# Reschedule of the prefix modulation and of the background w_ada accumulation among the streamed weight tiles

A Trainium2 kernel in raw Bass, reviewed for correctness before it was run.

## The reference

~~~python
import jax
import jax.numpy as jnp
from jax import lax
import numpy as np
D_MODEL = 2048
BATCH = 1
SEQ = 256
DEPTH = 1
GRID_W = 64
CTX_LEN = 256
HEAD_DIM = 128
N_Q_HEADS = 16
N_KV_HEADS = 4
Q_PER_KV = N_Q_HEADS // N_KV_HEADS
ATTN_WIDTH = N_Q_HEADS * HEAD_DIM
KV_WIDTH = N_KV_HEADS * HEAD_DIM
N_FOURIER_GROUPS = 4
FOURIER_GROUP_DIM = 256
FOURIER_WIDTH = N_FOURIER_GROUPS * FOURIER_GROUP_DIM
N_BRANCHES = 2
Q_END = ATTN_WIDTH
K_END = Q_END + KV_WIDTH
V_END = K_END + KV_WIDTH
F_END = V_END + FOURIER_WIDTH
IN_WIDTH = F_END + N_BRANCHES * D_MODEL
D_FF = 4 * D_MODEL
N_MOD = 6
Q_BLOCK = 128
ROPE_THETA = 10000.0
ROPE_AXIS_PAIRS = HEAD_DIM // 4
EPS = 1e-6
kernel_name = 'hybrid_gqa_fnet_adaln_prefix_block'
def rmsnorm(x, g):
    xf = x.astype(jnp.float32)
    xf = xf * lax.rsqrt(jnp.mean(xf * xf, axis=-1, keepdims=True) + EPS)
    return (xf * g.astype(jnp.float32)).astype(x.dtype)
def modulate(h, shift, scale):
    return h * (1 + scale) + shift
def axial_rope_tables(rows):
    inv = 1.0 / (ROPE_THETA ** (jnp.arange(ROPE_AXIS_PAIRS, dtype=jnp.float32) / ROPE_AXIS_PAIRS))
    row_ang = jnp.arange(rows, dtype=jnp.float32)[:, None] * inv
    col_ang = jnp.arange(GRID_W, dtype=jnp.float32)[:, None] * inv
    ang = jnp.concatenate([
        jnp.broadcast_to(row_ang[:, None, :], (rows, GRID_W, ROPE_AXIS_PAIRS)),
        jnp.broadcast_to(col_ang[None, :, :], (rows, GRID_W, ROPE_AXIS_PAIRS))], axis=-1)
    ang = ang.reshape(rows * GRID_W, 2 * ROPE_AXIS_PAIRS)
    return jnp.cos(ang), jnp.sin(ang)
def apply_rope(x, cos, sin):
    xf = x.astype(jnp.float32).reshape(x.shape[:-1] + (HEAD_DIM // 2, 2))
    x1, x2 = xf[..., 0], xf[..., 1]
    c = cos[None, :, None, :]
    s = sin[None, :, None, :]
    out = jnp.stack([x1 * c - x2 * s, x1 * s + x2 * c], axis=-1)
    return out.reshape(x.shape).astype(x.dtype)
def heads(t, n_heads):
    return t.reshape(t.shape[0], t.shape[1], n_heads, HEAD_DIM)
def block_attention(q, k, v):
    b, n = q.shape[0], q.shape[1]
    nblk = n // Q_BLOCK
    qb = q.reshape(b, nblk, Q_BLOCK, N_KV_HEADS, Q_PER_KV, HEAD_DIM).transpose(1, 0, 2, 3, 4, 5)
    scale = HEAD_DIM ** -0.5
    def one_block(q_blk):
        s = jnp.einsum('bqhgd,bkhd->bhgqk', q_blk, k).astype(jnp.float32) * scale
        p = jax.nn.softmax(s, axis=-1).astype(v.dtype)
        return jnp.einsum('bhgqk,bkhd->bqhgd', p, v)
    o = lax.map(one_block, qb)
    return o.transpose(1, 0, 2, 3, 4, 5).reshape(b, n, ATTN_WIDTH)
def fourier_mix(u):
    b, n = u.shape[0], u.shape[1]
    ug = u.astype(jnp.float32).reshape(b, n, N_FOURIER_GROUPS, FOURIER_GROUP_DIM)
    f = jnp.fft.fft2(ug, axes=(1, 3), norm='ortho').real
    return f.reshape(b, n, FOURIER_WIDTH).astype(u.dtype)
def merge_branches(attn_o, four_in, gate_logits, w_attn_o, w_fourier, w_out):
    a = attn_o @ w_attn_o
    f = fourier_mix(four_in) @ w_fourier
    g_a, g_f = jnp.split(gate_logits, N_BRANCHES, axis=-1)
    return (jax.nn.sigmoid(g_a) * a + jax.nn.sigmoid(g_f) * f) @ w_out
def sq_relu_mlp(h, w1, w2):
    return jnp.square(jax.nn.relu(h @ w1)) @ w2
def setup_inputs(seed: int = 0) -> dict:
    key = jax.random.key(seed)
    ks = jax.random.split(key, 17)
    def nrm(k, shape, scale):
        return jax.random.normal(k, shape, dtype=jnp.float32) * scale
    return {
        'x': nrm(ks[0], (BATCH, SEQ, D_MODEL), 1.0),
        'c': nrm(ks[1], (BATCH, D_MODEL), 1.0),
        'ctx': nrm(ks[2], (BATCH, CTX_LEN, D_MODEL), 1.0),
        'c_ctx': nrm(ks[3], (D_MODEL,), 1.0),
        'w_ada': nrm(ks[4], (DEPTH, D_MODEL, N_MOD * D_MODEL), 0.5 * D_MODEL ** -0.5),
        'b_ada': nrm(ks[5], (DEPTH, N_MOD * D_MODEL), 0.02),
        'norm1_g': 1.0 + nrm(ks[6], (DEPTH, D_MODEL), 0.02),
        'w_in': nrm(ks[7], (DEPTH, D_MODEL, IN_WIDTH), D_MODEL ** -0.5),
        'q_norm_g': 1.0 + nrm(ks[8], (DEPTH, HEAD_DIM), 0.02),
        'k_norm_g': 1.0 + nrm(ks[9], (DEPTH, HEAD_DIM), 0.02),
        'w_attn_o': nrm(ks[10], (DEPTH, ATTN_WIDTH, D_MODEL), ATTN_WIDTH ** -0.5),
        'w_fourier': nrm(ks[11], (DEPTH, FOURIER_WIDTH, D_MODEL), FOURIER_WIDTH ** -0.5),
        'w_out': nrm(ks[12], (DEPTH, D_MODEL, D_MODEL), D_MODEL ** -0.5),
        'norm2_g': 1.0 + nrm(ks[13], (DEPTH, D_MODEL), 0.02),
        'w1': nrm(ks[14], (DEPTH, D_MODEL, D_FF), D_MODEL ** -0.5),
        'w2': nrm(ks[15], (DEPTH, D_FF, D_MODEL), D_FF ** -0.5),
        'final_norm_g': 1.0 + nrm(ks[16], (D_MODEL,), 0.02),
    }
def reference(x, c, ctx, c_ctx, w_ada, b_ada, norm1_g, w_in, q_norm_g, k_norm_g,
              w_attn_o, w_fourier, w_out, norm2_g, w1, w2, final_norm_g):
    n_lat = x.shape[1]
    ROWS = n_lat // GRID_W
    cos, sin = axial_rope_tables(ROWS)
    xc = ctx
    for l in range(DEPTH):
        need_ctx_out = l < DEPTH - 1
        w_in_l = w_in[l]
        mod = jax.nn.silu(c) @ w_ada[l] + b_ada[l]
        mod_c = jax.nn.silu(c_ctx) @ w_ada[l] + b_ada[l]
        sh1, sc1, g1, sh2, sc2, g2 = jnp.split(mod[:, None, :], N_MOD, axis=-1)
        csh1, csc1, cg1, csh2, csc2, cg2 = jnp.split(mod_c, N_MOD, axis=-1)
        h = modulate(rmsnorm(x, norm1_g[l]), sh1, sc1)
        hc = modulate(rmsnorm(xc, norm1_g[l]), csh1, csc1)
        p = h @ w_in_l
        q = apply_rope(rmsnorm(heads(p[..., :Q_END], N_Q_HEADS), q_norm_g[l]), cos, sin)
        k = apply_rope(rmsnorm(heads(p[..., Q_END:K_END], N_KV_HEADS), k_norm_g[l]), cos, sin)
        v = heads(p[..., K_END:V_END], N_KV_HEADS)
        kc = rmsnorm(heads(hc @ w_in_l[:, Q_END:K_END], N_KV_HEADS), k_norm_g[l])
        vc = heads(hc @ w_in_l[:, K_END:V_END], N_KV_HEADS)
        k_all = jnp.concatenate([k, kc], axis=1)
        v_all = jnp.concatenate([v, vc], axis=1)
        o = block_attention(q, k_all, v_all)
        y = merge_branches(o, p[..., V_END:F_END], p[..., F_END:], w_attn_o[l], w_fourier[l], w_out[l])
        if need_ctx_out:
            qc = rmsnorm(heads(hc @ w_in_l[:, :Q_END], N_Q_HEADS), q_norm_g[l])
            pcr = hc @ w_in_l[:, V_END:]
            oc = block_attention(qc, kc, vc)
            yc = merge_branches(oc, pcr[..., :FOURIER_WIDTH], pcr[..., FOURIER_WIDTH:],
                                w_attn_o[l], w_fourier[l], w_out[l])
            xc = xc + cg1 * yc
            hc2 = modulate(rmsnorm(xc, norm2_g[l]), csh2, csc2)
            xc = xc + cg2 * sq_relu_mlp(hc2, w1[l], w2[l])
        x = x + g1 * y
        h2 = modulate(rmsnorm(x, norm2_g[l]), sh2, sc2)
        x = x + g2 * sq_relu_mlp(h2, w1[l], w2[l])
    return rmsnorm(x, final_norm_g)
_drawn_inputs = setup_inputs
def setup_inputs(seed=0):
    import zlib
    import numpy as np
    out = dict(_drawn_inputs(seed))
    spreads = {}
    factors = {'ctx': 6.324,
     'norm1_g': 8.0,
     'q_norm_g': 8.0,
     'k_norm_g': 8.0,
     'norm2_g': 5.904,
     'final_norm_g': 2.914}
    for name, (base, spread) in spreads.items():
        noise = np.random.default_rng([zlib.crc32(name.encode()), seed]).standard_normal(out[name].shape)
        drawn = base * np.exp(spread * noise) if base else spread * noise
        out[name] = jnp.asarray(drawn.astype(out[name].dtype))
    for name, factor in factors.items():
        out[name] = (out[name] * factor).astype(out[name].dtype)
    return out
~~~

## The kernel before

This version passed the check below.

Parts that the change does not touch are left out, as marked.

~~~python
from contextlib import ExitStack
import numpy as np
import concourse.bass as bass
from concourse import mybir
F32 = mybir.dt.float32
F32R = mybir.dt.float32r
ALU = mybir.AluOpType
ACT = mybir.ActivationFunctionType
AX = mybir.AxisListType
P = 128
D = 2048
T = 256
TB = T // P
KT = D // P
HD = 128
NH = 16
NKV = 4
QPK = NH // NKV
DFF = 4 * D
FW = 1024
FG = 256
NC = 1024
HC = 512
EPS = 1e-6
SCALE = HD ** -0.5
K0, V0, FO0, GA0, GF0 = 2048, 2560, 3072, 4096, 6144
RAW = 8
SPL = 4
AHEAD = 2
CHUNKS = [("K", 8), ("V", 8), ("F", 16), ("Q0", 16), ("Q1", 16), ("GA0", 16), ("GA1", 16),
          ("GF0", 16), ("GF1", 16), ("A0", 16), ("B0", 8), ("A1", 16), ("B1", 8), ("O0", 16), ("O1", 16)]
CI = {name: i for i, (name, _) in enumerate(CHUNKS)}
MODS = ["S0", "C0", "S1", "C1"]
MOD_BANKS = {"S0": (0, 1), "C0": (2, 3), "S1": (4, 7), "C1": (4, 7)}
K_AMONG = {("S1", 9): 1, ("S1", 15): 1}
TILES, _k = [], 0
for _name in MODS:
    for _n in range(KT):
        TILES.append((_name, _n))
        for _ in range(K_AMONG.get((_name, _n), 0)):
            TILES.append(("K", _k))
            _k += 1
MODS_END = len(TILES)
for _name, _n in CHUNKS:
    TILES += [(_name, k) for k in range(_k if _name == "K" else 0, _n)]
LAST = {name: m for m, (name, _) in enumerate(TILES)}
FIRST = {name: TILES.index((name, 0)) for name in LAST}
M1 = len(TILES)
N1 = DFF // NC
M2 = M1 + N1 * KT
N2 = DFF // P * (D // NC)
CI1 = len(CHUNKS)
ADA_COLS = [6, 7, 8, 9, 4, 5, 10, 11]
STREAM = []
ADA_AT = {}
ADA_END = {}
_units, _n = 0.0, 0
for _m, (_name, _k) in enumerate(TILES):
    STREAM.append(("M", _m, 0))
    _units += 0.0 if _m < MODS_END else 2.0 if _name in "KV" else 1.0
    ADA_AT[_m] = []
    while _n < 128 and _n < _units * 0.6:
        ADA_AT[_m].append(_n)
        STREAM.append(("A", _n // KT, _n % KT))
        if _n % KT == KT - 1:
            ADA_END[_m] = _n // KT
        _n += 1
assert _n == 128
S1 = len(STREAM)
STREAM_AT = {("M", m): i for i, (kind, m, _) in enumerate(STREAM) if kind == "M"}
SQX = {8 + 2 * n: n for n in range(4)}
XN = {16 + n: n for n in range(4)}
TAB_K = 21
MOD_COLS = {LAST[name] + (2 if p < 3 else 1): p for p, name in enumerate(MODS)}
XTR = {22 + 2 * n: (("x", "c")[n % 2], n // 2) for n in range(16)}
FOUR1 = {FIRST["Q0"] + 1 + d: d for d in range(8)}
FOUR2 = {FIRST["Q0"] + 9 + g: g for g in range(4)}
KTR = {FIRST["V"] + 6 + t: t for t in range(4)}
ROPE_Q = {FIRST[f"Q{c}"] + 17 + g: (c, g) for c in range(2) for g in range(4)}
QTR = {FIRST[f"Q{c}"] + 19 + g: (c, g) for c in range(2) for g in range(4)}
UNITS = NH * TB
SLOT0 = FIRST["Q1"] + 8
SLOTS = {SLOT0 + 2 * u: u for u in range(UNITS + 3)}
OH = {SLOT0 + 2 * UNITS + 1 + g: g for g in range(4)}
OL = {SLOT0 + 2 * (UNITS + 2) + g: g for g in range(4)}
MTR = {FIRST["B0"] + 10 + g: (0, g) for g in range(4)} | {FIRST["O0"] + 1 + g: (1, g) for g in range(4)}
XS_NOW = 3
G1_LOAD, G2_LOAD, X_LOAD = FIRST["Q0"] + 24, FIRST["A0"] + 4, FIRST["A1"] + 20
ADA_SUM = {m + 1: jc for m, jc in ADA_END.items()}
ADA_SUM = {min(m, M1 - 1): jc for m, jc in ADA_SUM.items()}
MISC = [("vec", 0)]
for _m in range(M1):
    if _m in MOD_COLS:
        MISC.append(("mod", MOD_COLS[_m]))
    if _m in XTR:
        MISC.append(XTR[_m])
    if _m in ADA_SUM:
        MISC += [("ada", ADA_SUM[_m], h) for h in range(1 if ADA_SUM[_m] < 4 else 2)]
    if _m in KTR:
        MISC.append(("k", KTR[_m]))
    if _m in FOUR1:
        MISC.append(("four1", FOUR1[_m]))
    if _m in FOUR2:
        MISC.append(("four2", FOUR2[_m]))
    if _m in QTR:
        MISC.append(("q", QTR[_m]))
    if _m in MTR:
        MISC.append(("m", MTR[_m]))
MISC += [("xs", g) for g in range(8)]
MISC_AT, _uses = {}, {4: 0, 5: 0, 6: 0, 7: 0}
_busy_from = next(i for i, k in enumerate(MISC) if k == ("q", (0, 3))) + 1
_busy_to = next(i for i, k in enumerate(MISC) if k == ("m", (0, 0)))
_turn = 0
for _i, _key in enumerate(MISC):
    if _key[0] in ("vec", "mod", "x", "c"):
        _b = (5, 6)[_i % 2]
    elif _busy_from <= _i < _busy_to:
        _b = 5
    else:
        _b = (5, 6, 7)[_turn % 3]
        _turn += 1
    MISC_AT[_key] = (_b, _uses[_b])
    _uses[_b] += 1
HI = [("f", g) for g in range(4)] + [("o", g) for g in range(4)]
HI += [("m", k) for k in MTR.values()] + [("xs", k) for k in range(KT)]
HI_AT = {key: i + 1 for i, key in enumerate(HI)}
def block_program(nc, x, c, ctx_, c_ctx, w_ada, b_ada, norm1_g, w_in, q_norm_g, k_norm_g,
                  w_attn_o, w_fourier, w_out, norm2_g, w1, w2, final_norm_g,
                  identity, dft, rope_c, rope_s, out):
    with ExitStack() as stack:
        base = (nc.sbuf_base + 63) // 64 * 64
        where = {}
        at = base
        for region, size in [("raw", RAW * NC * 4 // 1024), ("wh", 16), ("wl", 16), ("acc", 8), ("h", 32), ("x", 16), ("c", 32),
                             ("q", 16), ("kv", 16), ("f", 16), ("p", 8), ("g1", 8)]:
            where[region] = at
# ... lines 137 to 231 left out
        bank = [stack.enter_context(nc.psum_tensor(f"bank{i}", [P, HC], F32)) for i in range(8)]
        def sem(name):
            return stack.enter_context(nc.semaphore(name))
# ... lines 235 to 303 left out
        def wait_bank(eng, ci, last, b):
            if b < 3:
                eng.wait_ge(bank_full, 3 * ci + b + 1)
            else:
                eng.wait_ge(gemm_done, last + 1)
        @block.sync
        def _(sp):
            def slot_free(s):
# ... lines 312 to 314 left out
                if kind == "M":
                    sp.wait_ge(wl_done, a + 1)
                else:
                    sp.wait_ge(mac_step, a * KT + k + 1)
            def tile_source(m):
                name, k = TILES[m]
                r = slice(k * P, (k + 1) * P)
                if name in MODS:
                    chunk = "SC".index(name[0]) * 2 + int(name[1])
                    return w_ada[r, chunk * NC:(chunk + 1) * NC]
                if name in "KV":
                    col = K0 if name == "K" else V0
                    return w_in[2 * k * P:2 * (k + 1) * P, col:col + HC].rearrange("(t p) n -> p t n", p=P)
                col0 = {"F": FO0, "Q0": 0, "Q1": NC, "GA0": GA0, "GA1": GA0 + NC, "GF0": GF0, "GF1": GF0 + NC}
# ... lines 329 to 332 left out
            for s, (kind, a, k) in enumerate(STREAM):
                if kind == "M" and a == G1_LOAD:
                    b, n = MISC_AT["four2", 3]
                    sp.wait_ge(misc_full[b], n + 1)
                    sp.dma_start(g1row[:], b_ada[2 * D:3 * D].partition_broadcast(P)).then_inc(g1_in, 16)
                if kind == "M" and a == G2_LOAD:
                    sp.wait_ge(pv_done, UNITS)
                    sp.dma_start(g2row[:], b_ada[5 * D:6 * D].partition_broadcast(P)).then_inc(g2_in, 16)
                if kind == "M" and a == X_LOAD:
                    sp.wait_ge(gemm_done, LAST["A1"] + 1)
                    sp.dma_start(x1[:], x.rearrange("(b p) n -> p b n", p=P)).then_inc(xr_in, 16)
                slot_free(s)
                if kind == "M":
                    src = tile_source(a)
                else:
                    src = w_ada[k * P:(k + 1) * P, ADA_COLS[a] * NC:(ADA_COLS[a] + 1) * NC]
                dst = raw[:, s % RAW, :]
                if kind == "M" and TILES[a][0] in "KV":
                    dst = dst.rearrange("p (t n) -> p t n", t=2)
                sp.dma_start(dst, src).then_inc(raw_full[s % RAW], 16)
            def load_w1(i, k):
                s = S1 + k
                if isinstance(i, int) and i == 0 and k < RAW:
                    slot_free(s)
                else:
                    sp.wait_ge(wl_done, i * KT + (M1 + k - RAW + 1))
                sp.dma_start(raw[:, s % RAW, :], w1[k * P:(k + 1) * P, bass.ts(i, NC)])\
# ... lines 360 to 409 left out
        def _(act):
# ... lines 411 to 434 left out
            def split_hi(m_wait, slot_wait, s, m, n_raw):
# ... lines 436 to 438 left out
                nc.scalar.activation(wh[:, m % SPL, :], raw[:, s % RAW, :], ACT.Copy).then_inc(wh_done, 1)
            def modulate_hi(k):
                act.wait_ge(gain_ready, 1 if k < 4 else 2)
                for src, dst, vv in ((xhT, hT, 0), (chT, cT, 1)):
                    misc_wait_freed(act, (("x", "c")[vv], k))
# ... lines 444 to 458 left out
            def post(m):
                name, k = TILES[m]
                if m in SQX:
                    n = SQX[m]
# ... lines 463 to 466 left out
                    nc.scalar.activation(junk_x[:], t[:, n % 2, :], ACT.Square, accum_out=ssx[:, n:n + 1])\
                        .then_inc(sqx_ready, 1)
                if name in MODS and k == KT - 1:
                    p = MODS.index(name)
                    act.wait_ge(gemm_done, m + 1)
                    if p:
# ... lines 473 to 533 left out
                if m in SLOTS:
                    u = SLOTS[m]
                    if u < UNITS:
                        h, t = divmod(u, TB)
                        col = 8 * t + h % 8
                        act.wait_ge(nb_ready, u + 1)
                        if u >= 2:
                            act.wait_ge(pt_full, u - 1)
                        nc.scalar.activation(probs[:, u % 2, :], bank[4][:], ACT.Exp, bias=nb[:, u:u + 1],
                                             scale=qs[:, h // 8, col:col + 1], accum_out=rsum[:, u:u + 1])\
                            .then_inc(exp_done, 1)
                    if 2 <= u < UNITS + 2:
                        w = u - 2
                        act.wait_ge(pt_full, w + 1)
                        if w >= 2:
                            act.wait_ge(pv_done, w - 1)
                        nc.scalar.activation(probsT[:, w % 2, :, :].rearrange("p k q -> p (k q)"), bank[6][:], ACT.Copy)\
                            .then_inc(pt_ready, 1)
                    if 3 <= u:
                        w = u - 3
                        h, t = divmod(w, TB)
                        act.wait_ge(pv_done, w + 1)
                        nc.scalar.activation(oT[:, h, t * P:(t + 1) * P], bank[7][:, 0:P], ACT.Copy)\
                            .then_inc(o_ready, 1)
                for ch in range(2):
                    if m == LAST[f"GA{ch}"]:
                        if ch == 0:
                            misc_wait_full(act, ("q", (1, 3)))
                        evacuate(f"GA{ch}", ACT.Tanh, cut(gateA, ch * NC), scale=0.5)
                    if m == LAST[f"GF{ch}"]:
                        evacuate(f"GF{ch}", ACT.Tanh, cut(gateF, ch * NC), scale=0.5)
                if m in OH:
                    g = OH[m]
                    act.wait_ge(s_done, UNITS)
                    act.wait_ge(o_ready, 8 * (g + 1))
                    nc.scalar.activation(oS[0][:, 4 * g:4 * g + 4, :], oT[:, 4 * g:4 * g + 4, :], ACT.Copy)\
                        .then_inc(hi_done, 1)
                if m in MTR:
                    ch, g = MTR[m]
                    b = misc_wait_full(act, ("m", (ch, g)))
                    f = 8 * ch + 2 * g
                    nc.scalar.activation(mT[0][:, f:f + 2, :].rearrange("p f t -> p (f t)"), b[:], ACT.Copy, scale=0.5)\
                        .then_inc(hi_done, 1)
                for ch in range(2):
                    if m == LAST[f"O{ch}"]:
                        for b in range(4):
                            n = 4 * ch + b
                            act.wait_ge(x1_ready, n + 1)
                            if n:
                                act.wait_ge(sq1_ready, n)
                            nc.scalar.activation(junk_1[:, b, :], cut(x1, ch * NC)(b), ACT.Square,
                                                 accum_out=ss1[:, b % 2, 2 * ch + b // 2:2 * ch + b // 2 + 1])\
                                .then_inc(sq1_ready, 1)
            def modulate2_hi(g):
                b = misc_wait_full(act, ("xs", g))
                for j in range(2):
                    f = 2 * g + j
                    nc.scalar.activation(h2T[0][:, f, :], b[:, j * T:(j + 1) * T], ACT.Identity,
                                         bias=mods2[:, 0, f:f + 1], scale=gain2[:, f:f + 1]).then_inc(hi_done, 1)
            for m, (name, k) in enumerate(TILES):
                if name == "K":
                    modulate_hi(k)
                s = STREAM_AT["M", m]
                split_hi(m, m - SPL + 1 if m >= SPL else None, s, m, 16 * (s // RAW + 1))
                if m >= AHEAD:
                    post(m - AHEAD)
            def hi_1(i, k):
                s = S1 + k
                split_hi(None, i * KT + (M1 + k - SPL + 1), s, k, i * (16 * KT // RAW) + 16 * (s // RAW + 1))
            def hidden(i, g):
                act.wait_ge(hT_full, i * 4 + (g + 1))
                nc.scalar.activation(hid[:, bass.ds(i * 8 + 2 * g, 2), :], bank[4 + g][:].rearrange("p (f t) -> p f t", f=2),
                                     ACT.Square).then_inc(hid_ready, 1)
            for k in range(KT):
                hi_1(0, k)
                if k < AHEAD:
                    post(M1 - AHEAD + k)
                if k == AHEAD - 1:
                    for g in range(XS_NOW):
                        modulate2_hi(g)
                if AHEAD <= k and XS_NOW + k - AHEAD < 8:
                    modulate2_hi(XS_NOW + k - AHEAD)
            with nc.scalar.Fori(1, N1) as i:
                for k in range(KT):
                    hi_1(i, k)
                    if 3 <= k < 7:
                        hidden(i - 1, k - 3)
            def hi_2(g, j):
                s = S1 + j
                if j % 4 == 0:
                    q = j // 4
                    if not (isinstance(g, int) and g == 0):
                        act.wait_ge(gemm_done, g * 8 + (M2 + j - 4))
                    nc.scalar.activation(hidS[0][:, q, :, :], hid[:, bass.ds(g * 4 + 2 * q, 2), :], ACT.Copy)\
                        .then_inc(hs_hi, 1)
                split_hi(None, g * 8 + (M2 + j - SPL + 1), s, j,
                         g * (16 * 8 // RAW) + 16 * ((s + (M2 - M1)) // RAW + 1))
            for j in range(8):
                hi_2(0, j)
                if j == 1:
                    for g in range(4):
                        hidden(N1 - 1, g)
            with nc.scalar.Fori(1, N2 // 8) as g:
                for j in range(8):
                    hi_2(g, j)
            for b in range(8):
                n, half, t = b // 4, b // 2 % 2, b % 2
                act.wait_ge(x2_ready, b + 1)
                if b:
                    act.wait_ge(sq2_ready, b)
                nc.scalar.activation(junk_2[:, b, :], x1[:, t, n * NC + half * HC:n * NC + (half + 1) * HC], ACT.Square,
                                     accum_out=ss2[:, t, 2 * n + half:2 * n + half + 1]).then_inc(sq2_ready, 1)
        @block.vector
        def _(dve):
            steps = [0]
            def then(ins):
                steps[0] += 1
                ins.then_inc(dve_step, 1)
                dve.wait_ge(dve_step, steps[0])
            dve.wait_ge(tanh_ready, 1)
            then(nc.vector.tensor_scalar(th[:], th[:], 1.0, 0.5, ALU.add, ALU.mult))
            nc.vector.tensor_tensor(cc[:].rearrange("p k v -> p v k"), th[:],
# ... lines 656 to 668 left out
            def mod_columns(p):
# ... lines 670 to 679 left out
                if kind == 1:
# ... lines 681 to 686 left out
                    ins.then_inc(gain_ready, 1)
            def modulate_lo(k):
                for vv, (src, dst) in enumerate(((xhT, hT), (chT, cT))):
                    n = 2 * k + vv
                    misc_wait_freed(dve, (("x", "c")[vv], k))
                    dve.wait_ge(gain_ready, 1 if k < 4 else 2)
                    if n >= 2:
                        dve.wait_ge(h_lo, n - 1)
# ... lines 695 to 706 left out
            def mac(j):
                jc, k = divmod(j, KT)
                s = STREAM.index(("A", jc, k))
                dve.wait_ge(raw_full[s % RAW], 16 * (s // RAW + 1))
                if k == 0:
                    if jc == 0:
                        dve.wait_ge(gemm_done, MODS_END)
                        misc_wait_full(dve, ("mod", 3))
                    if jc >= 2:
                        misc_wait_full(dve, ("ada", jc - 2, 0 if jc < 6 else 1))
                    nc.vector.tensor_scalar(acc[:, jc % 2, :], raw[:, s % RAW, :], cc[:, k, 0:1], None, ALU.mult)\
                        .then_inc(mac_step, 1)
                else:
                    dve.wait_ge(mac_step, j)
                    nc.vector.scalar_tensor_tensor(acc[:, jc % 2, :], raw[:, s % RAW, :], cc[:, k, 0:1], acc[:, jc % 2, :],
# ... lines 722 to 735 left out
            def post(m):
# ... lines 737 to 742 left out
                if m == TAB_K:
                    dve.wait_ge(rope_in, 64)
                    rope_tables(1)
                if m in MOD_COLS and MOD_COLS[m] < 3:
                    mod_columns(MOD_COLS[m])
                if m in ADA_SUM:
                    jc = ADA_SUM[m]
                    if jc < 4:
# ... lines 751 to 756 left out
                        if kind == 1:
                            misc_wait_freed(dve, ("ada", jc, 0))
                            nc.vector.scalar_tensor_tensor(gain2[:, f], mods2[:, 1, f], 1.0,
                                                           cols[:, 48 + 8 * half:56 + 8 * half], ALU.add, ALU.mult)\
                                .then_inc(g_done, 1)
                    else:
                        row, arrived = ((g1row, g1_in), (g2row, g2_in))[(jc - 4) // 2]
                        dve.wait_ge(arrived, 16)
# ... lines 765 to 770 left out
                if 0 <= t < 4:
# ... lines 772 to 775 left out
                    if t < TB:
                        then(rotate(src, dst, t, NKV))
                    else:
                        then(nc.vector.tensor_tensor(d3, s3, gq[:, 1, :].unsqueeze(1).to_broadcast([P, NKV, HD]), ALU.mult))
                    if t == 3:
# ... lines 781 to 816 left out
                            .then_inc(pn_ready, 1)
                if m in OL:
                    g = OL[m]
                    dve.wait_ge(pv_done, UNITS)
                    dve.wait_ge(hi_done, HI_AT["o", g])
                    nc.vector.tensor_tensor(oS[1][:, 4 * g:4 * g + 4, :], oT[:, 4 * g:4 * g + 4, :],
                                            oS[0][:, 4 * g:4 * g + 4, :].bitcast(F32), ALU.subtract).then_inc(ol_done, 1)
                for ch in range(2):
                    if m == LAST[f"A{ch}"]:
                        dve.wait_ge(bank_free, 4 * CI["GF1"] + 4)
                        for b in range(4):
                            wait_bank(dve, CI[f"A{ch}"], m, b)
                            part = cut(gateA, ch * NC)(b)
                            nc.vector.scalar_tensor_tensor(part, part, 1.0, bank[b][:], ALU.add, ALU.mult)\
                                .then_inc(bank_free, 1)
                    if m == LAST[f"B{ch}"]:
                        for b in range(4):
                            wait_bank(dve, CI[f"B{ch}"], m, b)
                            part = cut(gateF, ch * NC)(b)
                            nc.vector.scalar_tensor_tensor(part, part, 1.0, bank[b][:], ALU.add, ALU.mult)\
                                .then_inc(bank_free, 1)
                        for b in range(4):
                            dve.wait_ge(bank_free, 4 * CI[f"B{ch}"] + b + 1)
                            part = cut(gateA, ch * NC)(b)
                            nc.vector.tensor_tensor(part, part, cut(gateF, ch * NC)(b), ALU.add).then_inc(mid_done, 1)
                    if m == LAST[f"O{ch}"]:
                        dve.wait_ge(xr_in, 16)
                        for b in range(4):
                            n = 4 * ch + b
                            wait_bank(dve, CI[f"O{ch}"], m, b)
                            col = ch * NC + b // 2 * HC
                            if ch:
                                dve.wait_ge(x1_ready, b + 1)
                            nc.vector.tensor_tensor(scr[:, b, :], bank[b][:], g1row[:, col:col + HC], ALU.mult)\
                                .then_inc(bank_free, 1)
                            dve.wait_ge(bank_free, 4 * CI[f"O{ch}"] + b + 1)
                            part = cut(x1, ch * NC)(b)
                            nc.vector.tensor_tensor(part, part, scr[:, b, :], ALU.add).then_inc(x1_ready, 1)
                if m in MTR:
                    ch, g = MTR[m]
                    b = misc_wait_full(dve, ("m", (ch, g)))
                    dve.wait_ge(hi_done, HI_AT["m", (ch, g)])
                    f = 8 * ch + 2 * g
                    nc.vector.scalar_tensor_tensor(mT[1][:, f:f + 2, :].rearrange("p f t -> p (f t)"), b[:], 0.5,
                                                   mT[0][:, f:f + 2, :].rearrange("p f t -> p (f t)").bitcast(F32),
                                                   ALU.mult, ALU.subtract)\
                        .then_inc(misc_free[MISC_AT["m", (ch, g)][0]], 1)
            def modulate2_lo(g):
                b = misc_wait_full(dve, ("xs", g))
                dve.wait_ge(hi_done, HI_AT["xs", 2 * g + 1])
                if g >= 2:
                    misc_wait_freed(dve, ("xs", g - 2))
                for j in range(2):
                    f = 2 * g + j
                    then(nc.vector.tensor_scalar(hmod2[:, g % 2, j, :], b[:, j * T:(j + 1) * T], gain2[:, f:f + 1],
                                                 mods2[:, 0, f:f + 1], ALU.mult, ALU.add))
                nc.vector.tensor_tensor(h2T[1][:, 2 * g:2 * g + 2, :], hmod2[:, g % 2, :, :],
                                        h2T[0][:, 2 * g:2 * g + 2, :].bitcast(F32), ALU.subtract)\
                    .then_inc(misc_free[MISC_AT["xs", g][0]], 1)
            for m, (name, k) in enumerate(TILES):
                if name == "K":
                    if k == 4:
                        mod_columns(3)
                    modulate_lo(k)
                split_lo(m + 1, STREAM_AT["M", m], m)
                for j in ADA_AT[m]:
                    mac(j)
                if m >= AHEAD:
                    post(m - AHEAD)
            def lo_1(i, k):
                split_lo(i * KT + (M1 + k + 1), S1 + k, k)
            def relu(i):
                for b in range(4):
                    if b < 3:
                        dve.wait_ge(bank_full, i * 3 + (3 * CI1 + b + 1))
                    else:
                        dve.wait_ge(gemm_done, i * KT + (M1 + KT))
                    if b == 0:
                        if not (isinstance(i, int) and i == 0):
                            dve.wait_ge(hT_full, i * 4)
                    nc.vector.tensor_scalar(hs[:, b % 2, b // 2 * HC:(b // 2 + 1) * HC], bank[b][:], 0.0, None, ALU.max)\
                        .then_inc(bank_free, 1)
            for k in range(KT):
                lo_1(0, k)
                if k < AHEAD:
                    post(M1 - AHEAD + k)
                if k == AHEAD - 1:
                    dve.wait_ge(rstd_ready, 5)
                    for half in range(2):
                        for t in range(TB):
                            nc.vector.tensor_scalar(xs[:, t, half * NC:(half + 1) * NC], x1[:, t, half * NC:(half + 1) * NC],
                                                    rs1[:, t:t + 1], None, ALU.mult).then_inc(xs_ready, 1)
                    dve.wait_ge(g_done, 2)
                    for g in range(XS_NOW):
                        modulate2_lo(g)
                if AHEAD <= k and XS_NOW + k - AHEAD < 8:
                    modulate2_lo(XS_NOW + k - AHEAD)
            with nc.vector.Fori(1, N1) as i:
                for k in range(KT):
                    lo_1(i, k)
                    if k == 1:
                        relu(i - 1)
            def lo_2(g, j):
                if j % 4 == 0:
                    q = j // 4
                    dve.wait_ge(hs_hi, g * 2 + (q + 1))
                    nc.vector.tensor_tensor(hidS[1][:, q, :, :], hid[:, bass.ds(g * 4 + 2 * q, 2), :],
                                            hidS[0][:, q, :, :].bitcast(F32), ALU.subtract).then_inc(hs_lo, 1)
                split_lo(g * 8 + (M2 + j + 1), S1 + j, j)
            for j in range(8):
                lo_2(0, j)
                if j == 1:
                    relu(N1 - 1)
            with nc.vector.Fori(1, N2 // 8) as g:
                for j in range(8):
                    lo_2(g, j)
            for b in range(8):
                n, half, t = b // 4, b // 2 % 2, b % 2
                if b % 4 < 3:
                    dve.wait_ge(bank_full, 3 * (CI1 + N1) + 3 * n + b % 4 + 1)
                else:
                    dve.wait_ge(gemm_done, M2 + N2 - 1 + n)
                col = n * NC + half * HC
                then(nc.vector.tensor_tensor(scr2[:, b, :], bank[b][:], g2row[:, col:col + HC], ALU.mult))
# ... lines 941 to 948 left out
        def _(pe):
# ... lines 950 to 954 left out
            def products(b, terms, start, stop):
                for j, (a_hi, a_lo, w_hi, w_lo) in enumerate(terms):
                    first, last = start and j == 0, stop and j == len(terms) - 1
                    nc.tensor.matmul(bank[b][:], a_hi, w_hi, start=first, stop=False)
                    nc.tensor.matmul(bank[b][:], a_hi, w_lo, start=False, stop=False)
# ... lines 960 to 985 left out
            def hook(m):
# ... lines 987 to 998 left out
                if m in ADA_SUM:
                    jc = ADA_SUM[m]
                    pe.wait_ge(mac_step, KT * (jc + 1))
                    if jc < 4:
# ... lines 1003 to 1006 left out
                        ins.then_inc(full, 1)
                    else:
                        for half in range(2):
                            b, full = misc_take(("ada", jc, half))
# ... lines 1011 to 1028 left out
                if m in FOUR2:
# ... lines 1030 to 1034 left out
                    for o in range(2):
                        for e in range(2):
                            for part, tab in ((0, 0), (1, 2 * FG)):
                                ins = nc.tensor.matmul(b[:, o * T:(o + 1) * T], dft_sb[:, e, tab + o * P:tab + (o + 1) * P],
                                                       ab[:, 2 * g + e, part * T:(part + 1) * T],
                                                       start=(e == 0 and part == 0), stop=(e == 1 and part == 1))
                    ins.then_inc(full, 1)
                if m in QTR:
# ... lines 1043 to 1050 left out
                if m in SLOTS:
                    u = SLOTS[m]
                    if u == 0:
# ... lines 1054 to 1056 left out
                        for bb in (6, 7):
                            pe.wait_ge(misc_free[bb], max(n + 1 for key, (x_, n) in MISC_AT.items()
                                                          if x_ == bb and MISC.index(key) < _busy_from))
                    if u < UNITS:
                        h, t = divmod(u, TB)
                        if h % 8 == 0 and t == 0:
                            for g in range(4):
                                misc_wait_freed(pe, ("q", (h // 8, g)))
# ... lines 1065 to 1087 left out
                if m in MTR:
                    ch, g = MTR[m]
                    if ch == 0 and g == 0:
                        pe.wait_ge(o_ready, UNITS)
                    pe.wait_ge(mid_done, 4 * (ch + 1))
                    token_transposes(("m", (ch, g)), gateA, 8 * ch + 2 * g)
            for m, (name, k) in enumerate(TILES):
                last = m == LAST[name]
                if name == "K":
                    pe.wait_ge(h_lo, 2 * (k + 1))
                pe.wait_ge(wl_done, m + 1)
                if name in MODS:
                    if name == "C1" and k == 0:
                        pe.wait_ge(modrow_ready, 6)
                    for half in range(2):
                        for part in (wh, wl):
                            ins = nc.tensor.matmul(bank[MOD_BANKS[name][half]][:], cc4[:, 4 * k:4 * k + P],
                                                   part[:, m % SPL, half * HC:(half + 1) * HC],
                                                   start=(k == 0 and part is wh), stop=(k == KT - 1 and part is wl))
                    ins.then_inc(gemm_done, 1)
                elif name in "KV":
                    for t in range(4):
                        if k == 0:
                            if name == "K":
                                pe.wait_ge(modrow_ready, 4)
                            else:
                                pe.wait_ge(bank_free, 4 * CI["K"] + t + 1)
                        a = hT if t < TB else cT
                        cols_t = slice(t % 2 * P, (t % 2 + 1) * P)
                        ins = products(t, [(a[0][:, 2 * k + j, cols_t], a[1][:, 2 * k + j, cols_t],
# ... lines 1118 to 1121 left out
                        elif last:
                            ins.then_inc(bank_full, 1)
                else:
                    a = {"A": oS, "B": yT, "O": mT}.get(name[0], hT)
                    if name[0] == "A" and k % 4 == 0:
                        pe.wait_ge(ol_done, k // 4 + 1)
                    if name == "B0" and k == 0:
                        for g in range(4):
                            misc_wait_freed(pe, ("four2", g))
                    if name[0] == "O" and k % 2 == 0 and name == "O0":
                        misc_wait_freed(pe, ("m", divmod(k // 2, 4)))
                    tile_products(a, k, m % SPL, range(4), k == 0, last, 4 * CI[name] - 3 if k == 0 else None)
                hook(m)
            def xs_transposes(g):
                pe.wait_ge(xs_ready, 2 if g < 4 else 4)
                token_transposes(("xs", g), xs, 2 * g)
            for g in range(XS_NOW):
                xs_transposes(g)
            def first_product(i, k):
                pe.wait_ge(wl_done, i * KT + (M1 + k + 1))
                if isinstance(i, int) and i == 0 and k % 2 == 0:
                    misc_wait_freed(pe, ("xs", k // 2))
                tile_products(h2T, k, k % SPL, range(4), k == 0, k == KT - 1,
                              i * 4 + (4 * CI1 - 3) if k == 0 else None)
            def hidden_transposes(i, g):
                if g == 0:
                    pe.wait_ge(bank_free, i * 4 + 4 * (CI1 + 1))
                if isinstance(i, int) and i == 0:
                    if g in (1, 2, 3):
                        pe.wait_ge(misc_free[4 + g], _uses[4 + g])
                else:
                    pe.wait_ge(hid_ready, i * 4 + (g - 3))
                for n in range(4):
# ... lines 1155 to 1172 left out
            def second_product(g, j, start, stop):
# ... lines 1174 to 1176 left out
                n = j % 2
                if start and j == 0:
                    pe.wait_ge(bank_free, 4 * (CI1 + N1))
                if start and j == 1:
                    pe.wait_ge(hid_ready, 4 * N1)
                q, e = divmod(j // 2, 2)
                tile_products([hidS[0][:, q, :, :], hidS[1][:, q, :, :]], e, j % SPL, range(4 * n, 4 * n + 4),
                              start and j < 2, stop and j >= 6)
            for j in range(8):
                second_product(0, j, True, False)
# ... lines 1187 to 1208 left out
INPUTS = ["x", "c", "ctx", "c_ctx", "w_ada", "b_ada", "norm1_g", "w_in", "q_norm_g", "k_norm_g", "w_attn_o",
          "w_fourier", "w_out", "norm2_g", "w1", "w2", "final_norm_g"]
def kernel(**inputs):
# ... lines 1212 to 1215 left out
    for name in INPUTS:
        a = np.ascontiguousarray(inputs[name])
        if a.shape[0] == 1 and a.ndim > 1:
            a = a[0]
        arrays[f"in_{name}"] = a
    arrays |= {f"in_{name}": a for name, a in constants().items()}
    for name, a in arrays.items():
        args.append(nc.dram_tensor(name, a.shape, mybir.dt.from_np(a.dtype), kind="ExternalInput").ap())
    out = nc.dram_tensor("out_0", (T, D), F32, kind="ExternalOutput").ap()
# ... lines 1225 to 1228 left out
~~~

## The change

The change takes work off the critical path around the K projection. A new table `MODULATE` makes ScalarE and VectorE prepare each pair of hT/cT feature tiles one or two stream tiles before the K tile that consumes it, except for pair 4, which must wait for the second half of the modulation columns. The background w_ada accumulation now starts two tiles later, so VectorE is free while K begins. Its rate rises from 0.60 to 0.62 per unit, and it still finishes within phase one.

~~~diff
--- before.py
+++ after.py
@@ -56,11 +56,11 @@
 ADA_END = {}
 _units, _n = 0.0, 0
 for _m, (_name, _k) in enumerate(TILES):
     STREAM.append(("M", _m, 0))
-    _units += 0.0 if _m < MODS_END else 2.0 if _name in "KV" else 1.0
+    _units += 0.0 if _m < MODS_END + 2 else 2.0 if _name in "KV" else 1.0
     ADA_AT[_m] = []
-    while _n < 128 and _n < _units * 0.6:
+    while _n < 128 and _n < _units * 0.62:
         ADA_AT[_m].append(_n)
         STREAM.append(("A", _n // KT, _n % KT))
         if _n % KT == KT - 1:
             ADA_END[_m] = _n // KT
@@ -72,8 +72,11 @@
 XN = {16 + n: n for n in range(4)}
 TAB_K = 21
 MOD_COLS = {LAST[name] + (2 if p < 3 else 1): p for p, name in enumerate(MODS)}
 XTR = {22 + 2 * n: (("x", "c")[n % 2], n // 2) for n in range(16)}
+MODULATE = {}
+for _k in range(8):
+    MODULATE.setdefault(TILES.index(("K", _k)) - (2 if _k < 4 else 0 if _k == 4 else 1), []).append(_k)
 FOUR1 = {FIRST["Q0"] + 1 + d: d for d in range(8)}
 FOUR2 = {FIRST["Q0"] + 9 + g: g for g in range(4)}
 KTR = {FIRST["V"] + 6 + t: t for t in range(4)}
 ROPE_Q = {FIRST[f"Q{c}"] + 17 + g: (c, g) for c in range(2) for g in range(4)}
@@ -590,10 +593,10 @@
                     f = 2 * g + j
                     nc.scalar.activation(h2T[0][:, f, :], b[:, j * T:(j + 1) * T], ACT.Identity,
                                          bias=mods2[:, 0, f:f + 1], scale=gain2[:, f:f + 1]).then_inc(hi_done, 1)
             for m, (name, k) in enumerate(TILES):
-                if name == "K":
-                    modulate_hi(k)
+                for f2 in MODULATE.get(m, []):
+                    modulate_hi(f2)
                 s = STREAM_AT["M", m]
                 split_hi(m, m - SPL + 1 if m >= SPL else None, s, m, 16 * (s // RAW + 1))
                 if m >= AHEAD:
                     post(m - AHEAD)
@@ -873,12 +876,12 @@
                 nc.vector.tensor_tensor(h2T[1][:, 2 * g:2 * g + 2, :], hmod2[:, g % 2, :, :],
                                         h2T[0][:, 2 * g:2 * g + 2, :].bitcast(F32), ALU.subtract)\
                     .then_inc(misc_free[MISC_AT["xs", g][0]], 1)
             for m, (name, k) in enumerate(TILES):
-                if name == "K":
-                    if k == 4:
+                for f2 in MODULATE.get(m, []):
+                    if f2 == 4:
                         mod_columns(3)
-                    modulate_lo(k)
+                    modulate_lo(f2)
                 split_lo(m + 1, STREAM_AT["M", m], m)
                 for j in ADA_AT[m]:
                     mac(j)
                 if m >= AHEAD:
~~~

## The check

The check is the build for the chip, then a run in the instruction-level simulator with its race detector on. The run must end, and the outputs must be finite and agree with the reference within bounds. The ways it can end:

A. it passes
B. a data race: two accesses to the same memory (SBUF, PSUM or DRAM) that nothing orders, a PSUM bank conflict among them
C. a semaphore race: a wait that different increments can meet, or an increment or clear that is not ordered with a wait and can change what the wait sees
D. deadlock or hang: instructions wait on each other for ever, whether the build finds the cycle, the simulator stops, or the run times out
E. NaN or inf turns up in an output or on the way
F. wrong values: finite, but they differ from the reference by more than the check allows
G. a read of memory that was never written or still holds another tile's data, or an access out of bounds
H. the build refuses the kernel: no space, an operand or instruction that the hardware rules do not allow, or a check of the builder such as low-precision accumulation
I. the chip stops the program with an error

## The review, before the run

**Positions.** S0 is tiles 0–15, C0 16–31, and S1 32–48 with K0 at 42. K1 is at 49, C1 at 50–65, and `MODS_END` is 66. K2–K7 are 66–71, V 72–79, F 80–95, Q0 96, Q1 112, and `M1` is 272. The new table is `MODULATE = {40:[0], 47:[1], 64:[2], 65:[3], 68:[4,5], 69:[6], 70:[7]}`. All eight pairs appear once, in ascending order, and ScalarE and VectorE walk the same table. The counts behind `h_lo` and `pe.wait_ge(h_lo, 2 * (k + 1))` therefore do not change.

**Early modulation, inputs.** Pair k needs transposes x,k at 22+4k and c,k at 24+4k, evacuated two iterations later. Pair 0 is ready by 26 and runs at 40. Pair 1 is ready by 30 and runs at 47. Pair 7 is ready by 54 and runs at 70. `misc_wait_freed` still guards each one. `gain_ready` ≥ 1 comes from `mod_columns(1)` in post(33), VectorE iteration 35, which is before 40.

**Second-half gains (deadlock check).** At VectorE iteration 68, `mod_columns(3)` waits for PE hook(66).
- Hook(66) follows tile 66, which needs h_lo ≥ 6 (VectorE iteration 64) and wl_done ≥ 67 (iteration 66).
- It also needs the C1 row that ScalarE evacuates in post(65), iteration 67.
- All of that lies before iteration 68 on each engine. Pair 5 runs after pair 4 in that iteration, so `gain_ready` ≥ 2 is already raised.

Putting pair 4 at 66 or 67 would have been the dangerous choice, and the table avoids it.

**hT/cT reuse.** Writes move at most two tiles earlier and go to per-pair slices. The old code already wrote pair 0 while later transposes were pending, so the token buffers cannot overlap that slice. The hmod ring keeps `h_lo, n - 1`. Any overlap in the omitted allocation code remains a small unknown.

**Accumulation stream.** Units now start at tile 68. The eight sums end at m = 80, 106, 131, 157, 183, 209, 235 and 260, so `assert _n == 128` holds. `ADA_SUM` becomes 81, 107, 132, 158, 184, 210, 236 and 261. S1 stays at 400, a multiple of 8. The last eight stream entries are all M tiles, so the hand-over to `load_w1` is sound. SP, ScalarE and VectorE all derive slots from `STREAM`, so the raw ring agrees.

**acc reuse.** mac(32) at tile 107 needs ada 0 (hook 81). mac(48) at 133 needs ada 1 (hook 107). mac(96) at 210 needs ada 4 (hook 184). mac(112) at 236 needs ada 5 (hook 210). Each producer is earlier. mac(0) still waits for `gemm_done` ≥ 66 and for the ("mod", 3) product.

**Misc banks.** `MISC`, `MISC_AT` and the G1_LOAD wait are all rebuilt from the new positions, and the visible parts of `hook` keep the list's order. Ada 0 now shares tile 81 with k3 (banks 5 and 6). Ada 1 shares 107 with four2 g=2 (banks 5 and 6). Each predecessor is freed by a post at iteration 80, 81, 106 or 107, which needs only tiles PE has already finished. The pre-attention total stays at 22 uses, so later banks are unchanged.

**Least trusted place: tile 132.** Ada 2 and q(1,1) both take bank 5, and attention unit 6 follows in the same hook.
- PE waits for q(1,0) to be freed (post 131), fills ada 2, then holds q(1,1) until VectorE post(132), iteration 134.
- ScalarE split 134 needs `gemm_done` ≥ 131, and PE has finished tile 132. ScalarE post(130) needs unit 5, done in hook(130).
- VectorE's `if m in ADA_SUM` stands before its slot work, so it frees bank 5 before waiting for unit 6.

There is no cycle. Tile 184 already had this pattern, with two halves on bank 5 ahead of a slot.

**Gate rows.** g1row is complete at iteration 212, before O0 ends at 255. g2row is complete at 263, before its use at the end. Arithmetic, shapes and dtypes are untouched.

Chances: A 90%, B 3%, C 1%, D 4%, E 0.3%, F 1%, G 0.4%, H 0.2%, I 0.1%.

Forecast: A.

## The result

The version passed the check.

## An earlier try

An earlier version of this change deadlocked:

~~~text
DeadlockException: Deadlock detected!
simulate(): machine quiescent with 5 timeline(s) still parked — deadlock:
  core 0 I-1207: parked on SemWait { wait: SyncWait { sync_type: semaphore, id: 147, ant_name: Some("sqk_ready"), wait_mode: sem_ge_imm, wait_value: Some(16), wait_reg: None }, receive_overhead_ns: 8 }
  core 0 I-1558: parked on SemWait { wait: SyncWait { sync_type: semaphore, id: 130, ant_name: Some("gain_ready"), wait_mode: sem_ge_imm, wait_value: Some(2), wait_reg: None }, receive_overhead_ns: 4 }
  core 0 I-286: parked on SemWait { wait: SyncWait { sync_type: semaphore, id: 135, ant_name: Some("wl_done"), wait_mode: sem_ge_imm, wait_value: Some(69), wait_reg: None }, receive_overhead_ns: 0 }
  core 0 I-3312: parked on SemWait { wait: SyncWait { sync_type: semaphore, id: 130, ant_name: Some("gain_ready"), wait_mode: sem_ge_imm, wait_value: Some(2), wait_reg: None }, receive_overhead_ns: 11 }
  core 0 I-5617: parked on SemWait { wait: SyncWait { sync_type: semaphore, id: 133, ant_name: Some("h_lo"), wait_mode: sem_ge_imm, wait_value: Some(10), wait_reg: None }, receive_overhead_ns: 12 }
  The program has branches, so an instruction said to be still to come may never run.
[cut]
~~~

From that version to this one:

~~~diff
--- before.py
+++ after.py
@@ -67,19 +67,21 @@
         _n += 1
 assert _n == 128
 S1 = len(STREAM)
 STREAM_AT = {("M", m): i for i, (kind, m, _) in enumerate(STREAM) if kind == "M"}
 SQX = {8 + 2 * n: n for n in range(4)}
 XN = {16 + n: n for n in range(4)}
 TAB_K = 21
 MOD_COLS = {LAST[name] + (2 if p < 3 else 1): p for p, name in enumerate(MODS)}
 XTR = {22 + 2 * n: (("x", "c")[n % 2], n // 2) for n in range(16)}
-MODULATE = {TILES.index(("K", k)) - (2 if k < 4 else 0 if k == 4 else 1): k for k in range(8)}
+MODULATE = {}
+for _k in range(8):
+    MODULATE.setdefault(TILES.index(("K", _k)) - (2 if _k < 4 else 0 if _k == 4 else 1), []).append(_k)
 FOUR1 = {FIRST["Q0"] + 1 + d: d for d in range(8)}
 FOUR2 = {FIRST["Q0"] + 9 + g: g for g in range(4)}
 KTR = {FIRST["V"] + 6 + t: t for t in range(4)}
 ROPE_Q = {FIRST[f"Q{c}"] + 17 + g: (c, g) for c in range(2) for g in range(4)}
 QTR = {FIRST[f"Q{c}"] + 19 + g: (c, g) for c in range(2) for g in range(4)}
 UNITS = NH * TB
 SLOT0 = FIRST["Q1"] + 8
 SLOTS = {SLOT0 + 2 * u: u for u in range(UNITS + 3)}
 OH = {SLOT0 + 2 * UNITS + 1 + g: g for g in range(4)}
@@ -586,20 +588,20 @@
                                                  accum_out=ss1[:, b % 2, 2 * ch + b // 2:2 * ch + b // 2 + 1])\
                                 .then_inc(sq1_ready, 1)
             def modulate2_hi(g):
                 b = misc_wait_full(act, ("xs", g))
                 for j in range(2):
                     f = 2 * g + j
                     nc.scalar.activation(h2T[0][:, f, :], b[:, j * T:(j + 1) * T], ACT.Identity,
                                          bias=mods2[:, 0, f:f + 1], scale=gain2[:, f:f + 1]).then_inc(hi_done, 1)
             for m, (name, k) in enumerate(TILES):
-                if m in MODULATE:
-                    modulate_hi(MODULATE[m])
+                for f2 in MODULATE.get(m, []):
+                    modulate_hi(f2)
                 s = STREAM_AT["M", m]
                 split_hi(m, m - SPL + 1 if m >= SPL else None, s, m, 16 * (s // RAW + 1))
                 if m >= AHEAD:
                     post(m - AHEAD)
             def hi_1(i, k):
                 s = S1 + k
                 split_hi(None, i * KT + (M1 + k - SPL + 1), s, k, i * (16 * KT // RAW) + 16 * (s // RAW + 1))
             def hidden(i, g):
                 act.wait_ge(hT_full, i * 4 + (g + 1))
@@ -869,22 +871,22 @@
                     misc_wait_freed(dve, ("xs", g - 2))
                 for j in range(2):
                     f = 2 * g + j
                     then(nc.vector.tensor_scalar(hmod2[:, g % 2, j, :], b[:, j * T:(j + 1) * T], gain2[:, f:f + 1],
                                                  mods2[:, 0, f:f + 1], ALU.mult, ALU.add))
                 nc.vector.tensor_tensor(h2T[1][:, 2 * g:2 * g + 2, :], hmod2[:, g % 2, :, :],
                                         h2T[0][:, 2 * g:2 * g + 2, :].bitcast(F32), ALU.subtract)\
                     .then_inc(misc_free[MISC_AT["xs", g][0]], 1)
             for m, (name, k) in enumerate(TILES):
-                if m in MODULATE:
-                    if MODULATE[m] == 4:
+                for f2 in MODULATE.get(m, []):
+                    if f2 == 4:
                         mod_columns(3)
-                    modulate_lo(MODULATE[m])
+                    modulate_lo(f2)
                 split_lo(m + 1, STREAM_AT["M", m], m)
                 for j in ADA_AT[m]:
                     mac(j)
                 if m >= AHEAD:
                     post(m - AHEAD)
             def lo_1(i, k):
                 split_lo(i * KT + (M1 + k + 1), S1 + k, k)
             def relu(i):
                 for b in range(4):
~~~

## Which parts matter

Each of these was run through the same check:

- the change without its part at lines 60 to 62 (from `_units += 0.0 if _m < MODS_END else 2.0 if _name in "KV" else 1.0`) of the kernel before: passed the check
- the change without its part at lines 594 to 595 (from `if name == "K":`) of the kernel before: passed the check

## Why

The risky part is the new placement of the eight feature pairs. By the tile list, K0 is tile 42, K1 is 49, and K2 to K7 are 66 to 71. `MODULATE` is therefore `{40:[0], 47:[1], 64:[2], 65:[3], 68:[4,5], 69:[6], 70:[7]}`. Pair 4 gets offset 0 from tile 68, and pair 5 gets offset 1 from tile 69, so both land on key 68. `setdefault(..., []).append(_k)` keeps both, in ascending order.

The earlier try shows what one slip does there. Its `MODULATE = {TILES.index(("K", k)) - ...: k for k in range(8)}` holds one value per key, so pair 5 replaced pair 4. On VectorE, `if MODULATE[m] == 4:` was then never true, and `mod_columns(3)` was never emitted. `post` calls `mod_columns` only for `MOD_COLS[m] < 3`, so the second increment of `gain_ready` had no producer in the code shown.

In code order, VectorE at tile 68 skips `mod_columns(3)` and enters `modulate_lo(5)`, which waits for `gain_ready` 2. ScalarE enters `modulate_hi(5)` with the same wait. PE at K4 waits for `h_lo` 2·(4+1) = 10, while pairs 0 to 3 gave 8. The wait for `wl_done` 69 fits SP freeing the slot of tile 68 with `sp.wait_ge(wl_done, a + 1)`. This is a missing producer, not a cycle. Hoisting `mod_columns(3)` alone would not have cured it: pair 5 would next wait for `h_lo` 9 under `dve.wait_ge(h_lo, n - 1)` with only 8 reached (not run).

In this version VectorE runs `mod_columns(3)`, `modulate_lo(4)` and `modulate_lo(5)` in that order at tile 68. The second-half columns come from PE's hook for tile 66. Tile 66 needs `h_lo` 6, given at VectorE's tile 64, and `wl_done` 67, given at tile 66. The C1 row is evacuated in ScalarE's `post(65)`, at its tile 67. All of this stands before tile 68 on each engine, where the earlier kernel also ran pair 4.

One tile earlier for pair 4 would put ScalarE's wait for `gain_ready` 2 ahead of its own `post(65)`, on which the producer appears to depend (not run).

The early pairs need only `gain_ready` 1, raised in VectorE's `post(33)` at tile 35, and pair 0 runs at tile 40. Their transposes are still guarded by `misc_wait_freed`. PE's `pe.wait_ge(h_lo, 2 * (k + 1))` keeps its meaning because the pairs stay ascending and none is dropped.

The w_ada stream now starts at tile 68. By count, the eight sums end at tiles 80 to 260, so `assert _n == 128` holds. Units reach 216 at tile 271, so a rate of 0.58 would give only 126 and fail the assertion (not run). The later `acc` reuse, the misc banks and the DMA slots are all derived again from `STREAM`, `ADA_SUM` and `MISC`.

The partial runs show how far the parts depend on one another. The old stream start and rate with the new `MODULATE` passed. ScalarE's old loop, which modulates at the K tile itself, passed with VectorE early. So ScalarE need not run as early as VectorE.

The evidence does not settle the reverse, VectorE late and ScalarE early (not run). The bodies of `mod_columns` and `modulate_lo` are partly left out. The parked wait for `sqk_ready` 16 belongs to an engine whose code is not printed; it may simply be downstream. No timing is shown.

## On a chip

Whether the earlier modulation and the later accumulation save any time on a chip is open, since no chip run and no timing is shown. The Trainium skill's page "ScalarE: Activation LUTs" reports `exp` measured up to 165 ULP off on trn2 for inputs in [1,2), and nothing shown says how much margin the check leaves for that.

## The review in hindsight

The forecast was right. The deciding step was to evaluate the table with real tile numbers: `MODULATE = {40:[0], 47:[1], 64:[2], 65:[3], 68:[4,5], 69:[6], 70:[7]}`, together with "All eight pairs appear once, in ascending order". That is exactly the property the earlier try lacked. The trace of the second-half gains, ending with "Pair 5 runs after pair 4 in that iteration", closed the other half of the deadlock.

One real weakness is emphasis. The place named as least trusted was tile 132, a shared misc bank. The earlier try shows that tile 68 was a fragile spot. The review warned there about moving pair 4 earlier ("Putting pair 4 at 66 or 67 would have been the dangerous choice"). It wrote the shared key out as `68:[4,5]`, but did not remark that the list value is what keeps pair 4 and the call to `mod_columns(3)` alive. The formula shows it: 68 − 0 and 69 − 1 are equal.

## What to carry to other kernels

When a schedule becomes a table keyed by step, evaluate every key and check whether two items share one; a one-value dict drops the earlier item without any error at build time. Then check what else hangs on the dropped item: here the call that raises `gain_ready` to 2 was tied to pair 4, and its loss parked ScalarE, VectorE and PE. When work is moved earlier, place each wait and its producer in code order on every engine, and give the item with a late input its own offset.
